# A change to a kernel

A Trainium2 kernel in Tile. Each change is traced through the code before it is run; then its result is given, and at the end why.

## The inputs

From the reference program:

~~~python
D_MODEL = 1024
BATCH = 1
SEQ = 256
DEPTH = 2
D_MIX = D_MODEL
D_FF = 2816
NSA_HEADS = 8
NSA_KV_GROUPS = 2
NSA_HEAD_DIM = 64
NSA_GROUP_SIZE = NSA_HEADS // NSA_KV_GROUPS
NSA_OUT = NSA_HEADS * NSA_HEAD_DIM
NSA_KV_DIM = NSA_KV_GROUPS * NSA_HEAD_DIM
CMP_BLOCK = 32
CMP_STRIDE = 16
SLC_BLOCK = 64
SLC_TOPK = 8
WINDOW = 512
Q_BLOCK = 128
POOL_WINDOWS = (2, 4, 8, 16)
POOL_GROUPS = 4
POOL_GROUP_DIM = 64
POOL_DIM = POOL_GROUPS * POOL_GROUP_DIM
GLA_HEADS = 4
GLA_KEY_DIM = 32
GLA_VAL_DIM = 64
GLA_GATE_RANK = 16
GLA_TAU = 16.0
GLA_CHUNK = 64
GLA_QK = GLA_HEADS * GLA_KEY_DIM
GLA_OUT = GLA_HEADS * GLA_VAL_DIM
IN_SPLITS = (NSA_OUT, NSA_KV_DIM, NSA_KV_DIM, NSA_KV_DIM, NSA_KV_DIM, NSA_KV_DIM, NSA_KV_DIM,
             3 * NSA_HEADS, POOL_DIM, GLA_QK, GLA_QK, GLA_OUT, GLA_GATE_RANK, GLA_OUT)
D_IN = NSA_OUT + 6 * NSA_KV_DIM + 3 * NSA_HEADS + POOL_DIM + 2 * GLA_QK + 2 * GLA_OUT + GLA_GATE_RANK
ALPHA = (2.0 * DEPTH) ** 0.25
LN_EPS = 1e-5
def setup_inputs(seed: int = 0) -> dict:
    key = jax.random.key(seed)
    ks = jax.random.split(key, 16)
    nrm = lambda k, shape, s: jax.random.normal(k, shape, jnp.float32) * s
    L = DEPTH
    return {
        "x": nrm(ks[0], (BATCH, SEQ, D_MODEL), 1.0),
        "ln_g": 1.0 + nrm(ks[1], (L, 3, D_MODEL), 0.05),
        "ln_b": nrm(ks[2], (L, 3, D_MODEL), 0.01),
        "ffn_wg": nrm(ks[3], (L, 2, D_MODEL, D_FF), D_MODEL ** -0.5),
        "ffn_wu": nrm(ks[4], (L, 2, D_MODEL, D_FF), D_MODEL ** -0.5),
        "ffn_wd": nrm(ks[5], (L, 2, D_FF, D_MODEL), BETA * D_FF ** -0.5),
        "w_in": nrm(ks[6], (L, D_MODEL, D_IN), D_MODEL ** -0.5),
        "w_out": nrm(ks[7], (L, D_MIX, D_MODEL), BETA * D_MIX ** -0.5),
        "cmp_pe": nrm(ks[8], (L, 2, CMP_BLOCK, NSA_HEAD_DIM), 0.1),
        "cmp_w1": nrm(ks[9], (L, 2, CMP_BLOCK * NSA_HEAD_DIM, NSA_HEAD_DIM), (CMP_BLOCK * NSA_HEAD_DIM) ** -0.5),
        "cmp_w2": nrm(ks[10], (L, 2, NSA_HEAD_DIM, NSA_HEAD_DIM), NSA_HEAD_DIM ** -0.5),
        "pool_w": nrm(ks[11], (L, POOL_GROUPS, POOL_GROUP_DIM, POOL_GROUP_DIM), POOL_GROUP_DIM ** -0.5),
        "pool_scale": 1.0 + nrm(ks[12], (L, POOL_DIM), 0.1),
        "gla_wa2": nrm(ks[13], (L, GLA_GATE_RANK, GLA_QK), GLA_GATE_RANK ** -0.5),
        "gla_ba": nrm(ks[14], (L, GLA_QK), 0.1),
        "gla_norm_g": 1.0 + nrm(ks[15], (L, GLA_OUT), 0.05),
    }
def setup_inputs(seed=0):
    import zlib
    import numpy as np
    out = dict(_drawn_inputs(seed))
    spreads = {}
    factors = {'cmp_pe': 5.413, 'gla_wa2': 3.987, 'gla_ba': 8.0, 'gla_norm_g': 7.548}
    for name, (base, spread) in spreads.items():
        noise = np.random.default_rng([zlib.crc32(name.encode()), seed]).standard_normal(out[name].shape)
        drawn = base * np.exp(spread * noise) if base else spread * noise
        out[name] = __import__('jax').numpy.asarray(drawn.astype(out[name].dtype))
    for name, factor in factors.items():
        out[name] = (out[name] * factor).astype(out[name].dtype)
    return out
~~~

## The kernel

This version passes the check below. Parts that the changes do not touch are left out, as marked.

~~~python
from contextlib import ExitStack
import numpy as np
import concourse.bass as bass
import concourse.tile as tile
from concourse import mybir
import concourse._compat as _compat
def _warn_once_fixed(msg, *args, **kwargs):
    pass
_compat.warn_once_per_call_stack = _warn_once_fixed
_compat.log.warn_once_per_call_stack = _warn_once_fixed
bass.log.warn_once_per_call_stack = _warn_once_fixed
F32 = mybir.dt.float32
F32R = mybir.dt.float32r
BF16 = mybir.dt.bfloat16
U8 = mybir.dt.uint8
AF = mybir.ActivationFunctionType
ALU = mybir.AluOpType
AX = mybir.AxisListType
L = 2
D = 1024
DFF = 2816
NCH = DFF // 256
ALPHA = (2.0 * L) ** 0.25
LN_EPS = 1e-5
RMS_EPS = 1e-6
BIG = 1e30
GELU_C = 0.7978845608028654
POOL_WINDOWS = (2, 4, 8, 16)
W3 = 296
GROUPS = (("n", 0, 1), ("n", 2, 3), ("s", 4, 5), ("n", 6, 7), ("s", 8, 9), ("n", 10))
SEVEN = (None, 0, None, 1, None, None, 2, None, None, 3, None)
WARM = ((7, 512), (4, 128))
WIN_ORDER = (3, 0, 1, 2, 4)
ORDER = ("g0 k0 g1 q0 k1 c v0 a0 a0 a0 a0 q1 v1 a0 r1 a0 a1 a1 r0 a1 a1 a1 a1 a1 a1 a1 a1 s "
         "p0 l0 w0 w0 w0 p1 w0 w1 l1 w1 w0 w1 w1 w1")
TAGS = {
    "b2": (("c0", "c1", "qm"), 4),
    "b1": (("zr", "sq", "pl", "c2", "gr", "kv"), 3),
    "b05": (("c3", "az", "mn", "gaT", "qt", "kt", "kq"), 6),
    "P": (("P",), 4),
    "pT": (("pT",), 3),
}
def build(ctx, tc, d):
    nc = tc.nc
    PE, ACT, DVE, POOL = nc.tensor, nc.scalar, nc.vector, nc.gpsimd
    cst = ctx.enter_context(tc.tile_pool(name="cst", bufs=1))
    wp = ctx.enter_context(tc.tile_pool(name="wp", bufs=1))
    act = ctx.enter_context(tc.tile_pool(name="act", bufs=1))
    mix = ctx.enter_context(tc.tile_pool(name="mix", bufs=2))
    psum = ctx.enter_context(tc.tile_pool(name="psum", bufs=2, space=bass.MemoryType.PSUM))
    X = []
    ACT.preload_act_table_set("silu_and_others")
    ident = cst.tile([128, 128], F32, name="ident")
    nc.sync.dma_start(out=ident, in_=d["ident"])
    def load_x(t, h):
        if h == 0:
            X.append(act.tile([128, D], F32, name=f"x{t}"))
        s = slice(h * 512, (h + 1) * 512)
        nc.sync.dma_start(out=X[t][:, s], in_=d["x"][0, t * 128:(t + 1) * 128, s])
    def const(name, shape, dt=F32):
        c = cst.tile(shape, dt, name=name)
        nc.sync.dma_start(out=c, in_=d[name])
        return c
    cau = cst.tile([128, 256], F32, name="cau")
    POOL.memset(cau[:, 0:128], 0.0)
    glam = cst.tile([128, 128], U8, name="glam")
    K = {}
    def late_constants():
        for nm, shape in (("cmask", [128, 2, 16]), ("mask8", [128, 8]), ("hmask", [128, 4]),
                          ("band", [128, 4, 128]), ("bandp", [128, 2, 4, 16])):
            K[nm] = const(nm, shape)
        nc.sync.dma_start(out=cau[:, 128:256], in_=d["cau"])
        tl = mix.tile([128, 128], F32, name="glamf", tag="b2", bufs=4)
        nc.sync.dma_start(out=tl, in_=d["glam"])
        DVE.tensor_copy(out=glam, in_=tl)
    warmed = []
    last_pe = [None]
    def warm_up():
        for n, w in WARM[len(warmed):][:1]:
            warmed.append(bank("acc", 1) if not warmed else warmed[0])
            for i in range(n):
                last_pe[0] = PE.matmul(warmed[0][:, :w], zw[:, 0:128], zw[:, :w], start=True, stop=True)
    zw = mix.tile([128, 512], BF16, name="zw", tag="b2", bufs=4)
    DVE.memset(zw, 0.0)
    ones = cst.tile([128, 64], F32, name="ones")
    POOL.memset(ones, 1.0)
    mhalf = cst.tile([128, 4], F32, name="mhalf")
# ... lines 88 to 90 left out
    for t in range(2):
        vbd.append(cst.tile([128, 2, 2, 64], F32, name=f"vbd{t}"))
        a = cst.tile([128, 4, 128], F32, name=f"at{t}")
        POOL.memset(a, 0.0)
        ats.append(a)
    grep = cst.tile([128, 4, 2, 16], F32, name="grep")
    POOL.memset(grep, 0.0)
    units = []
    def halves(src, w):
        units.append(lambda: [split_half(a, w) for a in src])
    def gate_up(l, f, c, q):
        return [d["wgu"][l, f, c, 2 * q + h] for h in range(2)]
    def seven(l, f, c):
        A, B, C, E = [], [], [], []
        def load(to, src, pool, **kw):
            for a in src:
                to.append(pool.tile([128, 1024], F32, **kw))
                last_dma[0] = nc.sync.dma_start(out=to[-1], in_=a)
        def less(a, b, to):
            for x, y, z in zip(a, b, to):
                DVE.tensor_sub(out=z, in0=x, in1=y)
        def parts(ts):
            return [split_tile(x, 1024) for x in ts]
        def f1():
            for h, a in enumerate(gate_up(l, f, c, 0)):
                load(A, [a], mix, name="fa", tag=f"qs{h}", bufs=1)
            return parts(A)
        def f2():
            load(B, gate_up(l, f, c + 1, 0), wp, name="raw", bufs=3)
            less(B, A, A)
            return parts(A)
        def f3():
            load(C, gate_up(l, f, c + 1, 1), mix, name="fc", tag="pT", bufs=3)
            less(C, B, B)
            return parts(B)
        def f4():
            less(C, A, A)
            return parts(A)
        def f5():
            load(E, gate_up(l, f, c, 1), wp, name="raw", bufs=3)
            return parts(E)
        def f6():
            return parts(C)
        def f7():
            less(E, A, A)
            return parts(A)
        return f1, f2, f3, f4, f5, f6, f7
    for l in range(L):
        def ffn_units(f):
            def down(c):
                if c >= 0:
                    halves([d["wd"][l, f, (2 * c + h) * 128:(2 * c + h + 1) * 128, :] for h in range(2)], 1024)
            for kind, *cs in GROUPS:
                if kind == "s":
                    fs = iter(seven(l, f, cs[0]))
                    for x in SEVEN:
                        if x is None:
                            units.append(next(fs))
                        else:
                            down(cs[0] - 4 + x)
                else:
                    for c in cs:
                        for q in range(2):
                            halves(gate_up(l, f, c, q), 1024)
            for c in range(NCH - 3, NCH):
                down(c)
        ffn_units(0)
        for c in WIN_ORDER:
            for q in range(2):
                if c == 3:
                    halves([d["win3"][l, 2 * q + h] for h in range(2)], 2 * W3)
                else:
                    halves([d["win"][l, min(c, 3), 2 * q + h] for h in range(2)], 1024)
        for q in range(4):
            halves([d["wout"][l, (2 * q + h) * 128:(2 * q + h + 1) * 128, :] for h in range(2)], 1024)
        ffn_units(1)
    made = []
    last_dma = [None]
    x1_after = []
    def split_tiles():
        return (wp.tile([128, 1024], F32R, name="wh", bufs=8), wp.tile([128, 1024], F32R, name="wl", bufs=8))
    def split_tile(raw, w):
        wh, wl = split_tiles()
        ACT.activation(out=wh[:, :w], in_=raw[:, :w], func=AF.Copy)
        DVE.tensor_sub(out=wl[:, :w], in0=raw[:, :w], in1=wh[:, :w].bitcast(F32))
        return wh, wl
    def split_half(src, w, parts=1, between=None):
        raw = wp.tile([128, 1024], F32, name="raw", bufs=3)
        wh, wl = split_tiles()
        for i in range(parts):
            s = slice(i * w // parts, (i + 1) * w // parts)
            last_dma[0] = nc.sync.dma_start(out=raw[:, s], in_=src[:, s])
            if between:
                between[i]()
            ACT.activation(out=wh[:, s], in_=raw[:, s], func=AF.Copy)
            DVE.tensor_sub(out=wl[:, s], in0=raw[:, s], in1=wh[:, s].bitcast(F32))
        return wh, wl
    def split_weights(n):
        while len(made) < min(n, len(units)):
            made.append(units[len(made)]())
    pos = [0, 0]
    ahead = [1]
    def unit(t):
        u = pos[t]
        pos[t] += 1
        split_weights(u + 1 + ahead[0])
        return made[u]
    def both():
        u = unit(0)
        assert unit(1) is u
        return u
    pinned = [False]
    def pe(ins):
        if pinned[0]:
            tc.keep_in_program_order(ins)
        last_pe[0] = ins
    def mm3(ps, xh, xl, wh, wl, start, stop):
        pe(PE.matmul(ps, xh, wh, start=start, stop=False))
        pe(PE.matmul(ps, xh, wl, start=False, stop=False))
        pe(PE.matmul(ps, xl, wh, start=False, stop=stop))
    def split(hi, lo, src):
        ACT.activation(out=hi, in_=src, func=AF.Copy)
        DVE.tensor_sub(out=lo, in0=src, in1=hi.bitcast(F32))
    class Bank:
        def __init__(self):
            self.first = None
        def mm(self, out, lhsT, rhs):
            if self.first is None:
                self.first = PE.matmul(out, lhsT, rhs, start=True, stop=False, skip_group_check=True)
            else:
                with tc.issue_after(self.first.ins):
                    PE.matmul(out, lhsT, rhs, start=False, stop=True, skip_group_check=True)
    def bank(kind, t):
        return psum.tile([128, 512], F32, name=f"{kind}{t}", bufs=2 if kind == "acc" else 1)
    def transposes(t, srcs, kind="tr"):
        p = bank(kind, t)
        for i, s in enumerate(srcs):
            last_pe[0] = PE.transpose(p[:, i * 128:(i + 1) * 128], s, ident)
        return p
    XT = [None, None]
    def make_xT(t, qs=(0, 1), sums=None):
        if 0 in qs:
            XT[t] = (act.tile([128, 8, 128], F32R, name=f"xh{t}"), act.tile([128, 8, 128], F32R, name=f"xl{t}"))
        xh, xl = XT[t]
        for q in qs:
            p = transposes(t, [X[t][:, (4 * q + i) * 128:(4 * q + i + 1) * 128] for i in range(4)], ("tr", "acc")[q])
            split(xh[:, 4 * q:4 * q + 4, :], xl[:, 4 * q:4 * q + 4, :], p.rearrange("p (a b) -> p a b", a=4))
            if sums is not None:
                if (t, q) != (1, 1):
                    f = sums[t, q] = mix.tile([128, 512], F32, name=f"a{t}{q}", tag=("c40", "c41", "at011")[2 * t + q], bufs=1)
                    ACT.activation(out=f, in_=p, func=AF.Copy)
                else:
                    f = sums["s"] = mix.tile([128, 512], F32, name="s1", tag="vblk", bufs=1)
                    DVE.tensor_add(out=f, in0=p, in1=sums[1, 0])
    def make_sums(sums):
        out = []
        s1, a11, a12, a21 = sums["s"], sums[0, 0], sums[0, 1], sums[1, 0]
        big = cst.tile([128, 2, 2, 4, 128], F32R, name="sb", tag="s_w1")
        def parts(f, i):
            tl = cst.tile([128, 2, 4, 128], F32R, name=f"sa{i}", tag=("ksh", "ksl")[i]) if i < 2 else big[:, i - 2]
            split(tl[:, 0], tl[:, 1], f.rearrange("p (a b) -> p a b", a=4))
            out.append((tl[:, 0], tl[:, 1]))
        parts(s1, 0)
        DVE.tensor_sub(out=s1, in0=s1, in1=a11)
        DVE.tensor_sub(out=a21, in0=a11, in1=a21)
        parts(a21, 1)
        parts(s1, 2)
        DVE.tensor_sub(out=a12, in0=a12, in1=s1)
        parts(a12, 3)
        s1, s3, s2, s4 = out
        return s1, s2, s3, s4
    lnp = {}
    def ln_params(l, i):
        if (l, i) not in lnp:
            r = []
            for nm in ("ln_g", "ln_b"):
                tl = act.tile([128, D], F32, name="lnp_" + nm)
                src = d[nm][l, i]
                src = bass.AP(tensor=src.tensor, offset=src.offset, ap=[[0, 128], [1, D]])
                (nc.gpsimd if l + i else nc.sync).dma_start(out=tl, in_=src)
                r.append(tl)
            lnp[l, i] = r
        return lnp[l, i]
    def layer_norm(t, accs, l, i):
        g, b = ln_params(l, i)
        x = X[t]
        st = mix.tile([128, 2, 6], F32, name=f"st{t}", bufs=1)
        for h in range(2):
            s = slice(h * 512, (h + 1) * 512)
            DVE.scalar_tensor_tensor(out=x[:, s], in0=x[:, s], scalar=ALPHA, in1=accs[h], op0=ALU.mult, op1=ALU.add)
            DVE.bn_stats(out=st[:, h, :], in_=x[:, s])
        mv = mix.tile([128, 2], F32, name=f"mv{t}", bufs=1)
        DVE.bn_aggr(out=mv, in_=st)
        ve = mix.tile([128, 2], F32, name=f"ve{t}", bufs=1)
        DVE.tensor_scalar(out=ve[:, 0:1], in0=mv[:, 1:2], scalar1=LN_EPS, scalar2=None, op0=ALU.add)
        POOL.tensor_tensor(out=ve[:, 1:2], in0=ve[:, 0:1], in1=mhalf[:, 0:1], op=ALU.pow)
        for h in range(2):
            s = slice(h * 512, (h + 1) * 512)
            DVE.scalar_tensor_tensor(out=x[:, s], in0=x[:, s], scalar=mv[:, 0:1], in1=g[:, s], op0=ALU.subtract,
                                     op1=ALU.mult)
            DVE.scalar_tensor_tensor(out=x[:, s], in0=x[:, s], scalar=ve[:, 1:2], in1=b[:, s], op0=ALU.mult,
                                     op1=ALU.add)
            if (l, i) == (L - 1, 2):
                nc.sync.dma_start(out=d["out"][0, t * 128:(t + 1) * 128, s], in_=x[:, s])
    class Ffn:
        def __init__(self, l, i, sums):
            self.l, self.i, self.sums = l, i, sums
            self.ps, self.hh, self.h = {}, {}, {}
            self.accs = [[], []]
            self.free = [("g", 0), ("g", 1), ("tr", 0), ("tr", 1)]
        def bank(self):
            which = self.free.pop(0)
            return which, bank(*which)
        def glu(self, t, c, q):
            xh, xl = XT[t]
            if q == 0:
                self.ps[t] = self.bank() if c else (None, bank("acc", t))
            which, ps = self.ps[t]
            u = unit(t)
            for h in range(2):
                wh, wl = u[h]
                for kk in range(2):
                    k = 4 * q + 2 * h + kk
                    s = slice(kk * 512, kk * 512 + 512)
                    mm3(ps, xh[:, k, :], xl[:, k, :], wh[:, s], wl[:, s], k == 0, k == 7)
                    x1_after.append(last_pe[0])
            if q == 0:
                return
            if c % 2 == 0:
                hh = cst.tile([128, 2, 256], F32, name=f"hh{t}", tag=("zA", "zB")[t])
                self.hh[t, c // 2] = [hh[:, 0], hh[:, 1]]
            with tc.high_priority():
                sg = act.tile([128, 256], F32, name="sg", bufs=2)
                ACT.activation(out=sg, in_=ps[:, 0:256], func=AF.Silu)
                DVE.scalar_tensor_tensor(out=self.hh[t, c // 2][c % 2], in0=sg, scalar=0.5, in1=ps[:, 256:512],
                                         op0=ALU.mult, op1=ALU.mult)
            if which:
                self.free.append(which)
        def product(self, ps, x, first=True):
            xh, xl = x
            u = both()
            for h in range(2):
                wh, wl = u[h]
                for kk in range(2):
                    k = 2 * h + kk
                    s = slice(kk * 512, kk * 512 + 512)
                    for n, (a, w) in enumerate(((xh, wh), (xh, wl), (xl, wh))):
                        pe(PE.matmul(ps, a[:, k, :], w[:, s], start=first and k == 0 and n == 0, stop=k == 3 and n == 2,
                                     skip_group_check=True))
        def strassen(self, c):
            s1, s2, s3, s4 = self.s
            a = [[tuple(p[:, 4 * q:4 * q + 4] for p in XT[t]) for q in range(2)] for t in range(2)]
            tags = iter(("c40", "c41", "at011", "vblk"))
            downs = iter(range(c - 4, c))
            def f32(name):
                return mix.tile([128, 512], F32, name=name, tag=next(tags), bufs=1)
            def down():
                n = next(downs)
                self.down(0, n)
                self.down(1, n)
            (w1, b1), (w5, b5) = self.bank(), self.bank()
            self.product(b1, a[0][0])
            with tc.high_priority():
                c11 = f32("c11")
                ACT.activation(out=c11, in_=b1, func=AF.Copy)
            for t in range(2):
                self.h_T(t, c // 2 - 1)
            down()
            self.product(b5, s1)
            down()
            w7, b7 = self.bank()
            self.product(b7, s3)
            self.product(b1, s2, False)
            with tc.high_priority():
                u = f32("u")
                ACT.activation(out=u, in_=b1, func=AF.Copy)
                c22 = f32("c22")
                DVE.tensor_add(out=c22, in0=b5, in1=u)
                DVE.tensor_add(out=c22, in0=b7, in1=c22)
            self.gated(1, c + 1, c22)
            down()
            w2, b2 = self.bank()
            self.product(b2, a[0][1])
            with tc.high_priority():
                DVE.tensor_add(out=c11, in0=b2, in1=c11)
            self.gated(0, c, c11)
            self.product(b5, s4, False)
            with tc.high_priority():
                c12 = f32("c12")
                DVE.tensor_add(out=c12, in0=b5, in1=u)
            self.gated(0, c + 1, c12)
            down()
            self.product(b7, a[1][1], False)
            with tc.high_priority():
                DVE.tensor_add(out=u, in0=b7, in1=u)
            self.gated(1, c, u)
            self.free.extend((w1, w2, w5, w7))
        def gated(self, t, c, x):
            with tc.high_priority():
                ACT.activation(out=x[:, 0:256], in_=x[:, 0:256], func=AF.Silu)
                DVE.scalar_tensor_tensor(out=x[:, 0:256], in0=x[:, 0:256], scalar=0.5, in1=x[:, 256:512], op0=ALU.mult,
                                         op1=ALU.mult)
            self.hh.setdefault((t, c // 2), [None, None])[c % 2] = x
        def h_T(self, t, g):
            src = self.hh.pop((t, g))
            if 2 * g == NCH - 1:
                src = src[:1]
            n = 2 * len(src)
            which, p = self.bank()
            for i, x in enumerate(x[:, j * 128:(j + 1) * 128] for x in src for j in range(2)):
                pe(PE.transpose(p[:, i * 128:(i + 1) * 128], x, ident))
            with tc.high_priority():
                hi = mix.tile([128, 4, 128], F32R, name="hi", tag="P", bufs=4)
                lo = mix.tile([128, 4, 128], F32R, name="lo", tag="b2", bufs=4)
                split(hi[:, 0:n], lo[:, 0:n], p[:, 0:128 * n].rearrange("p (a b) -> p a b", a=n))
            self.h[t, g] = (hi, lo)
            self.free.append(which)
        def down(self, t, c):
            accs = self.accs[t]
            if c == 0:
                accs.extend([bank("acc", t), bank("acc", t)])
            u = unit(t)
            hi, lo = self.h[t, c // 2]
            order = [(kk, h) for kk in range(2) for h in range(2)]
            if c == NCH - 1:
                order.sort(key=lambda o: o[1])
            for kk, h in order:
                wh, wl = u[kk]
                s = slice(h * 512, h * 512 + 512)
                k = 2 * (c % 2) + kk
                mm3(accs[h], hi[:, k, :], lo[:, k, :], wh[:, s], wl[:, s],
                    c == 0 and kk == 0, c == NCH - 1 and kk == 1)
        def middle(self):
            self.s = make_sums(self.sums)
            ahead[0] = 3
            pinned[0] = True
            for kind, *cs in GROUPS[1:]:
                if kind == "s":
                    self.strassen(cs[0])
                    continue
                for c in cs:
                    for q in range(2):
                        for t in range(2):
                            self.glu(t, c, q)
                        if c % 2 == 0 and q == 0:
                            for t in range(2):
                                self.h_T(t, c // 2 - 1)
                if not m0 and cs[0] == 6:
                    with tc.issue_after(last_dma[0].ins):
                        late_constants()
                        m0.append(Mix(0))
                        ln_params(0, 0)
            ahead[0] = 1
            pinned[0] = False
        def end(self, t, sums):
            self.down(t, NCH - 3)
            self.h_T(t, NCH // 2)
            self.down(t, NCH - 2)
            self.down(t, NCH - 1)
            layer_norm(t, self.accs[t], self.l, self.i)
            if (self.l, self.i) != (L - 1, 2):
                make_xT(t, sums=sums)
    def layer_small(l):
        s = {}
        q = nc.gpsimd if l else nc.sync
        def ld(nm, shape, src):
            tl = cst.tile(shape, F32, name="s_" + nm)
            q.dma_start(out=tl, in_=src)
            s[nm] = tl
        ld("wa2", [128, 128], d["wa2"][l])
# ... lines 461 to 463 left out
        ld("pe", [128, 2, 8, 4], d["pe"][l])
        ld("w1", [128, 16, 128], d["w1"][l])
        ld("w2k", [128, 128], d["w2k"][l])
        ld("w2v", [128, 64], d["w2v"][l])
        ld("pw", [128, 2, 128], d["pw"][l])
        return s
    class Mix:
        def __init__(self, l):
            self.l = l
            self.sm = layer_small(l)
            self.t = [dict(), dict()]
            self.sums = {}
            self.zA = cst.tile([128, 8, 16, 4], F32, name="zA")
            self.zB = cst.tile([128, 8, 16, 4], F32, name="zB")
            self.ksh = cst.tile([128, 2, 2, 256], F32R, name="ksh")
            self.ksl = cst.tile([128, 2, 2, 256], F32R, name="ksl")
    def mt(t, name, shape, dt=F32):
        for tag, (names, n) in TAGS.items():
            if name in names:
                return mix.tile(shape, dt, name=f"{name}{t}", tag=tag, bufs=n)
        return mix.tile(shape, dt, name=f"{name}{t}", bufs=1)
    def win_mm(m, t, n, kind):
        xh, xl = XT[t]
        ps = bank(kind, t)
        for q in range(2):
            u = unit(t)
            for h in range(2):
                wh, wl = u[h]
                for kk in range(2):
                    k = 4 * q + 2 * h + kk
                    s = slice(kk * n, kk * n + n)
                    mm3(ps[:, :n], xh[:, k, :], xl[:, k, :], wh[:, s], wl[:, s], k == 0, k == 7)
        return ps
    def chunk_gates(m, t):
# ... lines 498 to 502 left out
        if t == 0:
            silu = ACT.activation(out=grs, in_=ps[:, 0:256], func=AF.Silu)
            with tc.issue_after(silu.ins):
                m.table = ACT.preload_act_table_set("natural_log_exp_and_others")
        else:
            gr = mt(t, "gr", [128, 256])
            ACT.activation(out=gr, in_=ps[:, 0:256], func=AF.Copy)
        eg = v["eg"] = mt(t, "eg", [128, 3, 4, 2])
        egf = eg.rearrange("p a b c -> p (a b c)")
        with tc.issue_after(m.table.ins):
            ACT.activation(out=egf, in_=c3[:, 104:128], func=AF.Exp, scale=-1.0)
        DVE.tensor_scalar(out=egf, in0=egf, scalar1=1.0, scalar2=None, op0=ALU.add)
        if t == 1:
            ACT.activation(out=grs, in_=gr, func=AF.Exp, scale=-1.0)
            DVE.tensor_scalar(out=grs, in0=grs, scalar1=1.0, scalar2=None, op0=ALU.add)
            DVE.reciprocal(out=grs, in_=grs)
            POOL.tensor_mul(out=grs, in0=grs, in1=gr)
# ... lines 520 to 522 left out
        DVE.tensor_copy(out=gaT, in_=p[:, 0:128])
        zp = bank("tr", t)
        PE.matmul(zp[:, 0:128], sm["wa2"], gaT, start=True, stop=True)
        az = mt(t, "az", [128, 128])
        mn = mt(t, "mn", [128, 128])
        ba = sm["cols"][:, 0:1]
        ACT.activation(out=az, in_=zp[:, 0:128], func=AF.Abs, bias=ba)
        DVE.tensor_scalar(out=mn, in0=zp[:, 0:128], scalar1=ba, scalar2=0.0, op0=ALU.add, op1=ALU.min)
        ACT.activation(out=az, in_=az, func=AF.Exp, scale=-1.0)
        ACT.activation(out=az, in_=az, func=AF.Ln, bias=1.0)
        DVE.tensor_sub(out=mn, in0=mn, in1=az)
        bc = mt(t, "bc", [128, 128])
        for c in range(2):
            s = slice(c * 64, c * 64 + 64)
            DVE.tensor_tensor_scan(out=bc[:, s], data0=ones, data1=mn[:, s], initial=0.0, op0=ALU.mult, op1=ALU.add)
        bl = mt(t, "bl", [128, 2])
        DVE.tensor_scalar(out=bl, in0=bc[:, 63:128:64], scalar1=1.0 / 16, scalar2=None, op0=ALU.mult)
        eb = v["eb"] = mt(t, "eb", [128, 128])
        enb = v["enb"] = mt(t, "enb", [128, 128])
        ekh = v["ekh"] = mt(t, "ekh", [128, 128])
        ACT.activation(out=eb, in_=bc, func=AF.Exp, scale=1.0 / 16)
        ACT.activation(out=enb, in_=bc, func=AF.Exp, scale=-1.0 / 16)
        for c in range(2):
            s = slice(c * 64, c * 64 + 64)
            ACT.activation(out=ekh[:, s], in_=bc[:, s], func=AF.Exp, scale=-1.0 / 16, bias=bl[:, c:c + 1])
    def chunk_keys(m, t):
        sm = m.sm
# ... lines 550 to 562 left out
        for g in range(2):
            for par in range(2):
                src = p2[g * 64:(g + 1) * 64].rearrange("p k (i a r) -> p k i a r", a=8, r=2)[:, :, :, :, par]
                dst = zr5[par * 64:(par + 1) * 64, :, :, :, g].rearrange("p a i k -> p k i a")
                DVE.tensor_copy(out=dst, in_=src)
        for ab, z in ((0, m.zA), (1, m.zB)):
            DVE.tensor_tensor(out=z[:, :, t * 8:t * 8 + 8, :], in0=zr,
                              in1=sm["pe"][:, ab, :, None, :].to_broadcast([128, 8, 8, 4]), op=ALU.add)
    def compress(m):
        sm = m.sm
        hp = bank("tr", 1)
        for ab, z in ((0, m.zA), (1, m.zB)):
            for pp in range(8):
                PE.matmul(hp[:, 0:60], sm["w1"][:, ab * 8 + pp, :], z[:, pp, ab:ab + 15, :].rearrange("p a b -> p (a b)"),
                          start=(ab == 0 and pp == 0), stop=(ab == 1 and pp == 7))
        xg = mt("", "xg", [128, 2, 15])
        for kv in range(2):
# ... lines 580 to 582 left out
        DVE.tensor_mul(out=gs, in0=xg, in1=xg)
        DVE.scalar_tensor_tensor(out=gs, in0=gs, scalar=0.044715, in1=xg, op0=ALU.mult, op1=ALU.mult)
        DVE.scalar_tensor_tensor(out=gs, in0=gs, scalar=-30.0, in1=xg, op0=ALU.max, op1=ALU.add)
        ACT.activation(out=gs, in_=gs, func=AF.Exp, scale=-2.0 * GELU_C)
        DVE.tensor_scalar(out=gs, in0=gs, scalar1=1.0, scalar2=None, op0=ALU.add)
        DVE.reciprocal(out=gs, in_=gs)
        DVE.tensor_mul(out=gs, in0=gs, in1=xg)
        DVE.tensor_copy(out=grep[:, :, :, 0:15], in_=gs[:, None, :, :].to_broadcast([128, 4, 2, 15]))
        kp = bank("tr", 1)
        gflat = grep.rearrange("p a b c -> p (a b c)")
        PE.matmul(kp[:, 0:128], sm["w2k"], gflat, start=True, stop=True)
        kcb = m.kcb = mt("", "kcb", [128, 2, 2, 16], F32R)
        split(kcb[:, :, 0], kcb[:, :, 1], kp[:, 0:32].rearrange("p (a b) -> p a b", a=2))
        vp = bank("tr", 1)
        PE.matmul(vp[:, 0:64], gflat, sm["w2v"], start=True, stop=True)
        vblk = m.vblk = mt("", "vblk", [128, 8, 64])
        DVE.tensor_tensor(out=vblk, in0=vp[:, None, 0:64].to_broadcast([128, 8, 64]),
                          in1=K["mask8"][:, :, None].to_broadcast([128, 8, 64]), op=ALU.mult)
    def chunk_values(m, t):
        v, l = m.t[t], m.l
# ... lines 603 to 606 left out
        DVE.tensor_copy(out=c2, in_=ps[:, 256:512])
# ... lines 608 to 611 left out
        DVE.tensor_mul(out=qt, in0=gqT, in1=eb)
        DVE.tensor_mul(out=kt, in0=gkT, in1=enb)
        kq = mt(t, "kq", [128, 128])
        DVE.tensor_mul(out=kq[:, 0:64], in0=gkT[:, 0:64], in1=ekh[:, 0:64])
        DVE.tensor_copy(out=kq[:, 64:128], in_=kt[:, 64:128])
        qm = mt(t, "qm", [128, 2, 4, 64])
        DVE.tensor_tensor(out=qm, in0=qt.rearrange("p (c q) -> p c q", c=2)[:, :, None, :].to_broadcast([128, 2, 4, 64]),
                          in1=K["hmask"][:, None, :, None].to_broadcast([128, 2, 4, 64]), op=ALU.mult)
        qm2 = qm.rearrange("p c h q -> p c (h q)")
        a1 = bank("tr", t)
        bk = Bank()
        bk.mm(a1[:, 0:256], kt, qm2[:, 0, :])
        bk.mm(a1[:, 256:512], kq, qm2[:, 1, :])
        at = ats[t]
# ... lines 626 to 629 left out
        if t == 0:
            kh0 = m.kh0 = mt(t, "kh0", [128, 128])
            DVE.tensor_scalar(out=kh0[:, 0:64], in0=kq[:, 0:64], scalar1=eb[:, 127:128], scalar2=None, op0=ALU.mult)
            DVE.tensor_mul(out=kh0[:, 64:128], in0=gkT[:, 64:128], in1=ekh[:, 64:128])
        else:
            kh0 = m.kh0
            kh1 = mt(t, "kh1", [128, 128])
            DVE.tensor_scalar(out=kh1, in0=kh0, scalar1=eb[:, 63:64], scalar2=None, op0=ALU.mult)
            a3 = bank("tr", t)
            PE.matmul(a3[:, 0:256], kh0, qm2[:, 0, :], start=True, stop=True)
            PE.matmul(a3[:, 256:512], kh1, qm2[:, 1, :], start=True, stop=True)
# ... lines 641 to 644 left out
    def chunk_queries(m, t):
        v = m.t[t]
        ps = win_mm(m, t, 512, "g")
        qs = v["qs"] = mt(t, "qs", [128, 8, 128], F32R)
        ps8 = ps.rearrange("p (a d) -> p a d", a=8)
        for q in range(2):
# ... lines 651 to 653 left out
            p4 = p.rearrange("p (a b) -> p a b", a=4)
            o = qs[:, 4 * q:4 * q + 4, :]
            ACT.activation(out=o, in_=p4, func=AF.Copy, scale=-0.125)
            DVE.scalar_tensor_tensor(out=o[64:128], in0=p4[64:128], scalar=-0.125, in1=o[64:128].bitcast(F32), op0=ALU.mult,
                                     op1=ALU.subtract)
    def chunk_rest(m, t):
        v = m.t[t]
        ps = win_mm(m, t, 512, "g")
        c4 = v["c4"] = mt(t, "c4", [128, 512])
        ACT.activation(out=c4, in_=ps, func=AF.Copy)
    def cat_tiles(m, t):
        v = m.t[t]
        if "cat" not in v:
            v["cat"] = (act.tile([128, 8, 128], F32R, name=f"ch{t}", tag=f"xh{t}"),
                        act.tile([128, 8, 128], F32R, name=f"cl{t}", tag=f"xl{t}"))
        return v["cat"]
    def attention(m, t):
        v = m.t[t]
        qs, eg = v["qs"], v["eg"]
        cf = mt(t, "cf", [128, 4, 2, 2])
        sums = mt(t, "sums", [128, 4, 2, 2])
        mx = mt(t, "mx", [128, 4, 2, 2])
        if t == 0:
            items = [(j, (0, 1)) for j in range(4)]
            nk = 128
        else:
            items = [(j, (g,)) for j in range(4) for g in range(2)]
            nk = 256
        ng = 512 // nk
        P = {}
        def softmax(i):
            j, gs = items[i]
            gsl = slice(gs[0], gs[-1] + 1)
            sc = bank(("acc", "g")[i % 2], t)
            sc3 = sc.rearrange("p (a b) -> p a b", a=ng)
            bk = Bank()
            for n, g in enumerate(gs):
                for kk in (m.ksh, m.ksl):
                    bk.mm(sc3[:, 2 * n:2 * n + 2, :], qs[:, 2 * j + g, :], kk[:, g, :, 0:nk])
            pj = P[i] = mt(t, "P", [128, ng, nk])
            cfv = cf[:, j, gsl, :].rearrange("p a b -> p (a b)")
            for k in range(ng):
                g, br = gs[k // 2], k % 2
                DVE.tensor_tensor_reduce(out=pj[:, k, :], in0=sc3[:, k, :], in1=cau[:, 256 - nk:256], scale=1.0,
                                         scalar=BIG, op0=ALU.add, op1=ALU.min, accum_out=mx[:, j, g, br:br + 1])
                m.last_exp = ACT.activation(out=pj[:, k, :], in_=pj[:, k, :], func=AF.Exp, scale=-1.0,
                                            bias=mx[:, j, g, br:br + 1], accum_out=sums[:, j, g, br:br + 1])
            DVE.tensor_mul(out=cf[:, j, gsl], in0=sums[:, j, gsl], in1=eg[:, 1:3, j, gsl].rearrange("p b g -> p g b"))
            DVE.reciprocal(out=cfv, in_=cfv)
            DVE.tensor_tensor(out=pj, in0=pj, in1=cfv[:, :, None].to_broadcast([128, ng, nk]), op=ALU.mult)
        C = {}
        def cmp_softmax():
            kcb = m.kcb
            sc = bank("tr", t)
            bk = Bank()
            for h in range(8):
                bk.mm(sc[:, h * 32:(h + 1) * 32], qs[:, h, :], kcb[:, h % 2].rearrange("p a b -> p (a b)"))
            sc4 = sc[:, 0:256].rearrange("p (a k b) -> p a k b", a=8, k=2)
            pc = C["pc"] = mt(t, "pc", [128, 8, 16])
# ... lines 713 to 725 left out
        def cmp_transpose():
            p = transposes(t, [C["pc"].rearrange("p a b -> p (a b)")])
            pcT = C["pcT"] = mt(t, "pcT", [128, 128])
            DVE.tensor_copy(out=pcT, in_=p[:, 0:128])
        bks = [Bank(), Bank()]
        op = []
        PT = {}
        def transpose_p(i):
            pj = P.pop(i).rearrange("p a b -> p (a b)")
            p = transposes(t, [pj[:, k * 128:(k + 1) * 128] for k in range(4)])
            j, gs = items[i]
            if j % 2 == 0:
                PT[j // 2, gs[0]] = mt(t, "pT", [128, 4, 2, 128])
            ACT.activation(out=PT[j // 2, gs[0]][:, :, j % 2, :], in_=p.rearrange("p (a b) -> p a b", a=4), func=AF.Copy)
# ... lines 740 to 777 left out
        at, c4 = ats[t], v["c4"]
# ... lines 779 to 794 left out
        DVE.tensor_reduce(out=ms[:, 0:4], in_=sq, axis=AX.X, op=ALU.add)
        DVE.tensor_scalar(out=ms[:, 0:4], in0=ms[:, 0:4], scalar1=1.0 / 64, scalar2=RMS_EPS, op0=ALU.mult, op1=ALU.add)
        POOL.tensor_tensor(out=ms[:, 4:8], in0=ms[:, 0:4], in1=mhalf, op=ALU.pow)
        DVE.tensor_tensor(out=sq, in0=ob4, in1=ms[:, 4:8, None].to_broadcast([128, 4, 64]), op=ALU.mult)
        sqf = sq.rearrange("p a b -> p (a b)")
        DVE.tensor_mul(out=sqf, in0=sqf, in1=v["grs"])
# ... lines 801 to 820 left out
        DVE.tensor_copy(out=pl, in_=pb[:, 0:256].rearrange("p (a b) -> p a b", a=2))
# ... lines 822 to 845 left out
        make_xT(t, sums=m.sums)
    def run(g, n=None):
        k = 0
        while n is None or k < n:
            if next(g, "end") == "end":
                return
            k += 1
    def ffn(l, i, sums, after):
        f = Ffn(l, i, sums)
        if (l, i) == (0, 0):
# ... lines 856 to 885 left out
    sums = {}
# ... lines 887 to 909 left out
        sums = nxt
# ... lines 911 to 939 left out
    w1 = f["cmp_w1"].reshape(L, 2, 16, 128, 64)
    a["w1"] = c(w1.transpose(0, 3, 2, 1, 4).reshape(L, 128, 16, 128))
    w2 = f["cmp_w2"]
# ... lines 943 to 955 left out
    f4 = np.float32
# ... lines 957 to 974 left out
def kernel(**inputs):
# ... lines 976 to 979 left out
    for name, a in _layout(inputs).items():
        arrays["in_" + name] = a
        d[name] = nc.dram_tensor("in_" + name, a.shape, mybir.dt.from_np(a.dtype), kind="ExternalInput").ap()
    d["out"] = nc.dram_tensor("out_0_dram", (1, 256, D), F32, kind="ExternalOutput").ap()
# ... lines 984 to 989 left out
~~~

## The check

Each version is built for the chip and then run in the instruction-level simulator with its race detector on. The run must end, and the outputs must be finite and agree with the reference within bounds. A version can fail by a data race, a semaphore race, a deadlock, NaN or inf, wrong values, a read of memory that it has not written, or a refusal by the build. The simulator fills memory that was never written with NaN and refuses most reads of bytes that still belong to an earlier tile. Tile gives a tile its slot at its first write; tiles of one tag take their slots in the order in which the code first writes them, while other ready work may be reordered; a deadlock over slots is found when the kernel is built.

## Change 1, to the kernel above

~~~diff
--- before.py
+++ after.py
@@ -27,8 +27,8 @@
 GELU_C = 0.7978845608028654
 POOL_WINDOWS = (2, 4, 8, 16)
 W3 = 296
-GROUPS = (("n", 0, 1), ("n", 2, 3), ("s", 4, 5), ("n", 6, 7), ("s", 8, 9), ("n", 10))
-SEVEN = (None, 0, None, 1, None, None, 2, None, None, 3, None)
+GROUPS = (("n", 0, 1), ("n", 2, 3), ("s", 4, 3), ("s", 6, 3), ("s", 8, 2), ("n", 10))
+BEFORE = {2: (2, 5), 3: (2, 3, 5)}
 WARM = ((7, 512), (4, 128))
 WIN_ORDER = (3, 0, 1, 2, 4)
 ORDER = ("g0 k0 g1 q0 k1 c v0 a0 a0 a0 a0 q1 v1 a0 r1 a0 a1 a1 r0 a1 a1 a1 a1 a1 a1 a1 a1 s "
@@ -101,57 +101,46 @@
     def gate_up(l, f, c, q):
         return [d["wgu"][l, f, c, 2 * q + h] for h in range(2)]
     def seven(l, f, c):
-        A, B, C, E = [], [], [], []
-        def load(to, src, pool, **kw):
-            for a in src:
-                to.append(pool.tile([128, 1024], F32, **kw))
+        B = [[gate_up(l, f, c + j, i) for j in range(2)] for i in range(2)]
+        F, G = [], []
+        def add(to, src):
+            for x, a in zip(to, src):
+                nc.gpsimd.dma_start(out=x, in_=a, accum_op=ALU.add)
+            return parts(to)
+        def load(to, src, name, tags, bufs):
+            for a, tag in zip(src, tags):
+                to.append(mix.tile([128, 1024], F32, name=name, tag=tag, bufs=bufs))
                 last_dma[0] = nc.sync.dma_start(out=to[-1], in_=a)
-        def less(a, b, to):
-            for x, y, z in zip(a, b, to):
-                DVE.tensor_sub(out=z, in0=x, in1=y)
         def parts(ts):
             return [split_tile(x, 1024) for x in ts]
         def f1():
-            for h, a in enumerate(gate_up(l, f, c, 0)):
-                load(A, [a], mix, name="fa", tag=f"qs{h}", bufs=1)
-            return parts(A)
-        def f2():
-            load(B, gate_up(l, f, c + 1, 0), wp, name="raw", bufs=3)
-            less(B, A, A)
-            return parts(A)
-        def f3():
-            load(C, gate_up(l, f, c + 1, 1), mix, name="fc", tag="pT", bufs=3)
-            less(C, B, B)
-            return parts(B)
-        def f4():
-            less(C, A, A)
-            return parts(A)
+            load(F, B[0][0], "fa", ("qs0", "qs1"), 1)
+            return parts(F)
         def f5():
-            load(E, gate_up(l, f, c, 1), wp, name="raw", bufs=3)
-            return parts(E)
-        def f6():
-            return parts(C)
-        def f7():
-            less(E, A, A)
-            return parts(A)
-        return f1, f2, f3, f4, f5, f6, f7
+            load(G, B[0][1], "fc", ("pT", "pT"), 3)
+            for x, y in zip(F, G):
+                DVE.tensor_add(out=x, in0=x, in1=y)
+            return parts(F)
+        return (f1, f5, lambda: add(G, B[1][1]), lambda: [split_half(a, 1024) for a in B[1][0]], lambda: add(F, B[1][1]),
+                lambda: [split_half(a, 1024) for a in B[1][1]], lambda: add(F, B[1][0]))
     for l in range(L):
         def ffn_units(f):
             def down(c):
                 if c >= 0:
                     halves([d["wd"][l, f, (2 * c + h) * 128:(2 * c + h + 1) * 128, :] for h in range(2)], 1024)
+            n = 0
             for kind, *cs in GROUPS:
                 if kind == "s":
-                    fs = iter(seven(l, f, cs[0]))
-                    for x in SEVEN:
-                        if x is None:
-                            units.append(next(fs))
-                        else:
-                            down(cs[0] - 4 + x)
+                    for i, x in enumerate(seven(l, f, cs[0])):
+                        if i in BEFORE[cs[1]]:
+                            down(n)
+                            n += 1
+                        units.append(x)
                 else:
                     for c in cs:
                         for q in range(2):
                             halves(gate_up(l, f, c, q), 1024)
+            assert n == NCH - 3
             for c in range(NCH - 3, NCH):
                 down(c)
         ffn_units(0)
@@ -241,7 +230,7 @@
                     ACT.activation(out=f, in_=p, func=AF.Copy)
                 else:
                     f = sums["s"] = mix.tile([128, 512], F32, name="s1", tag="vblk", bufs=1)
-                    DVE.tensor_add(out=f, in0=p, in1=sums[1, 0])
+                    DVE.tensor_sub(out=f, in0=p, in1=sums[1, 0])
     def make_sums(sums):
         out = []
         s1, a11, a12, a21 = sums["s"], sums[0, 0], sums[0, 1], sums[1, 0]
@@ -251,11 +240,11 @@
             split(tl[:, 0], tl[:, 1], f.rearrange("p (a b) -> p a b", a=4))
             out.append((tl[:, 0], tl[:, 1]))
         parts(s1, 0)
-        DVE.tensor_sub(out=s1, in0=s1, in1=a11)
+        DVE.scalar_tensor_tensor(out=s1, in0=s1, scalar=-1.0, in1=a11, op0=ALU.mult, op1=ALU.subtract)
         DVE.tensor_sub(out=a21, in0=a11, in1=a21)
         parts(a21, 1)
         parts(s1, 2)
-        DVE.tensor_sub(out=a12, in0=a12, in1=s1)
+        DVE.scalar_tensor_tensor(out=a12, in0=a12, scalar=-1.0, in1=s1, op0=ALU.mult, op1=ALU.subtract)
         parts(a12, 3)
         s1, s3, s2, s4 = out
         return s1, s2, s3, s4
@@ -297,6 +286,7 @@
             self.l, self.i, self.sums = l, i, sums
             self.ps, self.hh, self.h = {}, {}, {}
             self.accs = [[], []]
+            self.n = 0
             self.free = [("g", 0), ("g", 1), ("tr", 0), ("tr", 1)]
         def bank(self):
             which = self.free.pop(0)
@@ -337,29 +327,34 @@
                     for n, (a, w) in enumerate(((xh, wh), (xh, wl), (xl, wh))):
                         pe(PE.matmul(ps, a[:, k, :], w[:, s], start=first and k == 0 and n == 0, stop=k == 3 and n == 2,
                                      skip_group_check=True))
-        def strassen(self, c):
+        def strassen(self, c, downs):
             s1, s2, s3, s4 = self.s
             a = [[tuple(p[:, 4 * q:4 * q + 4] for p in XT[t]) for q in range(2)] for t in range(2)]
             tags = iter(("c40", "c41", "at011", "vblk"))
-            downs = iter(range(c - 4, c))
             def f32(name):
                 return mix.tile([128, 512], F32, name=name, tag=next(tags), bufs=1)
-            def down():
-                n = next(downs)
-                self.down(0, n)
-                self.down(1, n)
+            def down(i):
+                if i in BEFORE[downs]:
+                    for t in range(2):
+                        self.down(t, self.n)
+                    self.n += 1
             (w1, b1), (w5, b5) = self.bank(), self.bank()
             self.product(b1, a[0][0])
             with tc.high_priority():
                 c11 = f32("c11")
                 ACT.activation(out=c11, in_=b1, func=AF.Copy)
+            self.product(b5, s1)
             for t in range(2):
                 self.h_T(t, c // 2 - 1)
-            down()
-            self.product(b5, s1)
-            down()
+            down(2)
             w7, b7 = self.bank()
             self.product(b7, s3)
+            down(3)
+            w2, b2 = self.bank()
+            self.product(b2, a[0][1])
+            with tc.high_priority():
+                DVE.tensor_add(out=c11, in0=b2, in1=c11)
+            self.gated(0, c, c11)
             self.product(b1, s2, False)
             with tc.high_priority():
                 u = f32("u")
@@ -367,29 +362,23 @@
                 c22 = f32("c22")
                 DVE.tensor_add(out=c22, in0=b5, in1=u)
                 DVE.tensor_add(out=c22, in0=b7, in1=c22)
-            self.gated(1, c + 1, c22)
-            down()
-            w2, b2 = self.bank()
-            self.product(b2, a[0][1])
-            with tc.high_priority():
-                DVE.tensor_add(out=c11, in0=b2, in1=c11)
-            self.gated(0, c, c11)
+            self.gated(1, c + 1, c22, -1.0)
+            down(5)
             self.product(b5, s4, False)
             with tc.high_priority():
                 c12 = f32("c12")
                 DVE.tensor_add(out=c12, in0=b5, in1=u)
-            self.gated(0, c + 1, c12)
-            down()
+            self.gated(0, c + 1, c12, -1.0)
             self.product(b7, a[1][1], False)
             with tc.high_priority():
                 DVE.tensor_add(out=u, in0=b7, in1=u)
             self.gated(1, c, u)
-            self.free.extend((w1, w2, w5, w7))
-        def gated(self, t, c, x):
+            self.free.extend((w2, w1, w5, w7))
+        def gated(self, t, c, x, sign=1.0):
             with tc.high_priority():
-                ACT.activation(out=x[:, 0:256], in_=x[:, 0:256], func=AF.Silu)
-                DVE.scalar_tensor_tensor(out=x[:, 0:256], in0=x[:, 0:256], scalar=0.5, in1=x[:, 256:512], op0=ALU.mult,
-                                         op1=ALU.mult)
+                ACT.activation(out=x[:, 0:256], in_=x[:, 0:256], func=AF.Silu, scale=sign)
+                DVE.scalar_tensor_tensor(out=x[:, 0:256], in0=x[:, 0:256], scalar=0.5 * sign, in1=x[:, 256:512],
+                                         op0=ALU.mult, op1=ALU.mult)
             self.hh.setdefault((t, c // 2), [None, None])[c % 2] = x
         def h_T(self, t, g):
             src = self.hh.pop((t, g))
@@ -421,20 +410,20 @@
                 mm3(accs[h], hi[:, k, :], lo[:, k, :], wh[:, s], wl[:, s],
                     c == 0 and kk == 0, c == NCH - 1 and kk == 1)
         def middle(self):
-            self.s = make_sums(self.sums)
             ahead[0] = 3
             pinned[0] = True
             for kind, *cs in GROUPS[1:]:
                 if kind == "s":
-                    self.strassen(cs[0])
-                    continue
-                for c in cs:
+                    self.strassen(*cs)
+                for c in (cs if kind == "n" else ()):
                     for q in range(2):
                         for t in range(2):
                             self.glu(t, c, q)
-                        if c % 2 == 0 and q == 0:
+                        if c == cs[-1] and q == 0:
                             for t in range(2):
                                 self.h_T(t, c // 2 - 1)
+                    if c == 2:
+                        self.s = make_sums(self.sums)
                 if not m0 and cs[0] == 6:
                     with tc.issue_after(last_dma[0].ins):
                         late_constants()
~~~

### Trace

1. The diff, hunk by hunk.
   - `GROUPS` becomes n(0,1), n(2,3), s(4,3), s(6,3), s(8,2), n(10). `BEFORE` replaces `SEVEN`.
   - `seven` is rewritten: F in tags `qs0`/`qs1`, G in `pT`, and accumulating DMAs on the gpsimd queue.
   - `ffn_units` places downs from `BEFORE` with a counter `n` and asserts 8.
   - `make_xT` and `make_sums` change signs.
   - `Ffn.__init__` gains `self.n`.
   - `strassen` reorders its products, downs and banks; `gated` takes `sign`.
   - `middle` moves `make_sums` to after c=2 and moves the `h_T` call from `c % 2 == 0 and q == 0` to `c == cs[-1] and q == 0`. This touches tags `zA`/`zB` (hh) and PSUM banks g0, g1, tr0, tr1.

2. Do units and consumers still match? With three downs the maker's order is unit 0, unit 1, down, unit 2, down, unit 3, unit 4, down, unit 5, unit 6. The consumer runs products 0 and 1, `down(2)`, product 2, `down(3)`, product 3, product 4, `down(5)`, product 5, product 6. These are equal. With two downs the one before unit 3 is absent on both sides. The count is 3+3+2 = 8 = NCH-3, so the assert holds, and `end` takes 8, 9 and 10. Closed.

3. Is the algebra right? `B[i][j] = gate_up(l, f, c + j, i)`, so the units are B11, B11+B12, B12+B22, B21, B11+B12+B22, B22, and the sum of all four. The sums are s1 = A22-A21, s3 = A11-A21, s2 = -s1-A11 = A21-A22-A11, and s4 = -A12-s2 = A11+A22-A12-A21.
   - u = A11·B11 + s2(B11+B12+B22) = -A11(B12+B22) + (A21-A22)(B11+B12+B22).
   - b7+u = A21·B11 - A22(B11+B12+B22). Adding b5 = (A22-A21)(B11+B12) gives -A21·B12 - A22·B22 = -C22.
   - b5 + s4·B22 + u = -A11·B12 - A12·B22 = -C12.
   - b7 + A22·(all) + u = A21·B11 + A22·B21 = C21.
   - c11 = A11·B11 + A12·B21.
   
   For the negated two, `scale=sign` gives silu(-x), and 0.5·sign times the up half restores the other sign. Closed.

4. Are the accumulating DMAs legal and ordered? They are f32 to f32, issued from GpSimd, and the Trainium skill's DMA page ties accumulate to SWDGE. The page warns that nothing holds the bytes between an accumulate's read and write, so another access must wait for the semaphore. F and G are tiles: the load, the DVE add, the ACT/DVE reads in `split_tile` and the next accumulate all touch the same tile, and Tile tracks those dependencies and emits the semaphores. Closed on tile accesses.

5. Do F and G hold their slots safely? F takes `qs0` and `qs1` (one buffer each) until unit 6. G takes two of the three `pT` slots until unit 2. The next strassen's F needs only this F's unit-6 readers, which are earlier ACT and DVE instructions. Closed.

6. Do the h_T groups match the downs? s4 calls `h_T` for group 1, s6 for group 2, s8 for group 3 and n10 for group 4. Downs 0, 1 and 2 in s4 need groups 0 and 1; 3, 4 and 5 in s6 need groups 1 and 2; 6 and 7 need group 3. Each `self.h` entry exists by then. Group 0 comes from n(2,3), now at c=3, q=0. Closed for indices, but that last move needs its slots traced.

7. What does the later `h_T(t, 0)` do to the hh slot? `glu` at q=1 of an even c runs `hh = cst.tile([128, 2, 256], F32, name=f"hh{t}", tag=("zA", "zB")[t])`. The pool `cst` has `bufs=1`, so group 0 and group 1 of one t share a single slot. Group 0's tile is read by `PE.transpose(..., x, ident)` in `h_T(t, 0)`.
   - Before: at c=2, q=0 `h_T(t, 0)` read it, and then c=2, q=1 wrote group 1's tile.
   - After: `cs[-1]` is 3, so nothing happens at c=2, q=0. At c=2, q=1 the `scalar_tensor_tensor` into `self.hh[t, 1][0]` is the first write of group 1's tile, while group 0's tile still has its transposes to come at c=3.
   
   That write must wait until group 0's tile is released, which is after the `h_T(t, 0)` transposes. Data is not overwritten, since the release depends on all accessors. It is a pure wait.

8. Can those transposes run while that write is waiting? Banks by hand: `free` begins as g0, g1, tr0, tr1. c=0 uses acc. c=1 takes and returns g0 and g1, giving [tr0, tr1, g0, g1] with both t done; `ffn` is partly left out, but for any order four names exist.
   - c=2, q=0: t0 takes tr0 and t1 takes tr1; free is [g0, g1].
   - c=2, q=1: the Python list appends both; free is [g0, g1, tr0, tr1].
   - c=3, q=0: t0 takes g0 and t1 takes g1; free is [tr0, tr1].
   - `h_T(0, 0)`: `which, p = self.bank()` gives tr0, the bank of c=2, t0.
   
   Whichever names come first, c=3 holds two of the four banks and the other two are those c=2 just returned.

9. Does tr0 get released? `bank` makes kinds other than acc with one buffer, so the new p takes its slot only when c=2's `ps` is released. That `ps` is read by the Silu and by `DVE.scalar_tensor_tensor(out=self.hh[t, c // 2][c % 2], in0=sg, scalar=0.5, in1=ps[:, 256:512], ...)`. That instruction is the very write that waits in step 7.
   
   The loop for t=0 is: the STT waits for the `zA` slot; `zA` waits for the transposes of hh group 0; the first transpose writes p and waits for the tr0 slot; tr0 waits for the STT's read of `ps`.

10. Could something open the loop? `tc.high_priority()` changes only priority. `pe` keeps the PE instructions in program order, so the transposes cannot move ahead; even unpinned, tiles of one tag are first written in code order, so p follows c=2's `ps` in tr0 and group 1 follows group 0 in `zA`. A second slot is absent for both tags. For t=1 the same holds with `zB` and tr1. No schedule opens it.

11. Remaining places. `make_sums` after c=2 writes `ksh`, `ksl` and `s_w1` before s4 uses them, and STT with two SBUF f32 inputs is an ordinary DVE form. c=10 is `cs[-1]` of its own group at q=0, so its `h_T` still precedes the hh write at q=1. `cs[0] == 6` now meets the s group, where `late_constants` still runs.

12. Weighing: algebra, unit order and accumulate ordering close. The moved `h_T` makes a slot cycle between single-buffer `zA` and a single-buffer PSUM bank, in the first FFN, on every schedule. The build should report it before any simulation, so the forecast is a deadlock.

Verdict before the run: it deadlocks (chance of passing: 3 in 100).

### Result

The version deadlocked.

~~~text
DeadlockException: Deadlock detected!
Tile fa_769 (needed by I-770, InstDMACopy from kernel.py::113) is waiting for a slot of tag 'qs0' of pool 'mix' (bufs=1); all of that tag's slots are held by fa_387.
Tile fa_771 (needed by I-772, InstDMACopy from kernel.py::113) is waiting for a slot of tag 'qs1' of pool 'mix' (bufs=1); all of that tag's slots are held by fa_389.
Tile fc_807 (needed by I-808, InstDMACopy from kernel.py::113) is waiting for a slot of tag 'pT' of pool 'mix' (bufs=3); all of that tag's slots are held by fc_446, fc_448, fc_805.
Tile hh0_411 (needed by I-414, InstTensorScalarPtr from kernel.py::315) is waiting for a slot of tag 'zA' of pool 'cst' (bufs=1); all of that tag's slots are held by hh0_225.
Tile hh1_427 (needed by I-430, InstTensorScalarPtr from kernel.py::315) is waiting for a slot of tag 'zB' of pool 'cst' (bufs=1); all of that tag's slots are held by hh1_241.
Tile tr0_485 (needed by I-486, InstMatmult from kernel.py::390) is waiting for a slot of tag 'tr0' (without tag= or offset=, a tile's tag is its name) of pool 'psum' (bufs=1); all of that tag's slots are held by tr0_325.
Tile wh_549 (needed by I-551, InstActivation from kernel.py::163) is waiting for a slot of tag 'wh' (without tag= or offset=, a tile's tag is its name) of pool 'wp' (bufs=8); all of that tag's slots are held by wh_351, wh_357, wh_391, wh_395, wh_452, wh_456, wh_504, wh_510.
Tile raw_621 (needed by I-624, InstDMACopy from kernel.py::171) is waiting for a slot of tag 'raw' (without tag= or offset=, a tile's tag is its name) of pool 'wp' (bufs=3); all of that tag's slots are held by raw_571, raw_577, raw_615.
If the tiles on a line above must be live at the same time, raise bufs= for their tag or give some of them another tag.
  line 973, in kernel: with tile.TileContext(nc) as tc:
~~~

## Trying a fix

Steps 7 to 9 found it: hh0_411 and hh1_427 wait for hh0_225 and hh1_241 in `zA`/`zB`, while tr0_485, the transpose target, waits for tr0_325, c=2's product bank. The `wh`, `raw`, `qs0`, `qs1` and `pT` lines are the later work queued behind this cycle.

~~~diff
--- before.py
+++ after.py
@@ -420,5 +420,5 @@
                         for t in range(2):
                             self.glu(t, c, q)
-                        if c == cs[-1] and q == 0:
+                        if c % 2 == 0 and q == 0:
                             for t in range(2):
                                 self.h_T(t, c // 2 - 1)
~~~

Group 0 is transposed at c=2, q=0, before group 1's first write, using the two banks c=2 does not hold. c=10 still transposes group 4. The new `strassen` order keeps at most two groups in the four-slot `P` and `b2` tags, and its `c40` reuse in s6 and s8 waits for transposes already able to run. Unrun until now are the accumulating DMAs, the sign changes and the later slot reuse; the trace supports them, so a pass is likely. Chance of passing: 87 in 100.

The patched version passed the check.

The run confirms that the patched version builds, ends in the simulator and agrees with the reference; it was not run on a chip. The patch cures the fault by restoring one moved condition. It gives up the later place of group 0's transposes, at c=3, and keeps the rest of the change, whose hunks no run tested alone. That the `wh`, `raw`, `qs0`, `qs1` and `pT` lines are backlog stays an inference.

## Why change 1 failed

The rule is Tile's slot rule, shown by the message: a tile waits at its first write until a slot of its tag is free. The original kernel was protected by running both `h_T` calls for group 0 after c=2, q=0 and before q=1. Their transposes could then read the old tiles without waiting for the write that needs those tiles' slots.

On a chip. The build stops while the instructions are being ordered, so no program exists and nothing reaches a chip.

The trace in hindsight. The forecast of a deadlock was right, and by the real cause. Steps 7 to 9 decided it. The message prints both slot waits of the cycle for t=0, and the code gives the two data dependencies that join them; for t=1 it prints the `zB` edge and no tr1 line. The patched version keeps the algebra, unit order and accumulating DMAs, so the simulator accepts what steps 2 to 5 closed. Step 8 rested on a bank order partly in the left-out `ffn`; the tr0 line agrees with it. Step 6's group indices recount correctly: downs 0 to 7 need groups 0 to 3.

To carry over. When a change moves the reader of a single-slot tile past the first write of its successor, find the slot that the reader's own output needs at its new place, here a PSUM bank: if that slot cannot be released before the successor's first write, the waits form a cycle.
